# A change to a kernel

A Trainium2 kernel in Tile for eight cores. Each change is traced through the code before it is run; then its result is given, and at the end why.

## The inputs

From the reference program:

~~~python
D_MODEL = 1024
BATCH = 1
SEQ = 512
DEPTH = 1
CHUNK = 64
Q_BLOCK = 128
GLA_HEADS = 4
GLA_DK = 64
GLA_DV = 128
GLA_LOWRANK = 16
GLA_TAU = 16.0
FOX_HEADS = 8
FOX_HD = 64
D_FF = 2816
CONV_W = 3
EPS = 1e-6
GLA_WIDTH = GLA_HEADS * GLA_DV
FOX_WIDTH = FOX_HEADS * FOX_HD
IN_SPLITS = (GLA_HEADS * GLA_DK, GLA_HEADS * GLA_DK, GLA_WIDTH, GLA_WIDTH, GLA_LOWRANK,
             FOX_WIDTH, FOX_WIDTH, FOX_WIDTH, FOX_HEADS, D_MODEL, D_MODEL)
IN_COLS = sum(IN_SPLITS)
IN_OFFSETS = tuple(int(v) for v in np.cumsum(IN_SPLITS)[:-1])
kernel_name = 'hybrid_gla_fox_convffn_block'
_drawn_inputs = setup_float32
def setup_float32(seed: int = 0) -> dict:
    key = jax.random.key(0)
    ks = jax.random.split(key, 20)
    L = DEPTH
    nrm = jax.random.normal
    return {
        'x': nrm(ks[0], (BATCH, SEQ, D_MODEL), jnp.float32),
        'norm_mix_g': 1.0 + 0.02 * nrm(ks[1], (L, D_MODEL), jnp.float32),
        'w_in': nrm(ks[2], (L, D_MODEL, IN_COLS), jnp.float32) * D_MODEL ** -0.5,
        'gla_alpha_w2': nrm(ks[3], (L, GLA_LOWRANK, GLA_HEADS * GLA_DK), jnp.float32) * GLA_LOWRANK ** -0.5,
        'gla_alpha_b': 0.1 * nrm(ks[4], (L, GLA_HEADS * GLA_DK), jnp.float32),
        'gla_out_norm_g': 1.0 + 0.02 * nrm(ks[5], (L, GLA_WIDTH), jnp.float32),
        'fox_forget_b': 3.0 + nrm(ks[6], (L, FOX_HEADS), jnp.float32),
        'fox_q_norm_g': 1.0 + 0.02 * nrm(ks[7], (L, FOX_HD), jnp.float32),
        'fox_k_norm_g': 1.0 + 0.02 * nrm(ks[8], (L, FOX_HD), jnp.float32),
        'gate_b': 0.1 * nrm(ks[9], (L, 2, D_MODEL), jnp.float32),
        'w_gla_branch': nrm(ks[10], (L, GLA_WIDTH, D_MODEL), jnp.float32) * GLA_WIDTH ** -0.5,
        'w_fox_branch': nrm(ks[11], (L, FOX_WIDTH, D_MODEL), jnp.float32) * FOX_WIDTH ** -0.5,
        'w_out': nrm(ks[12], (L, D_MODEL, D_MODEL), jnp.float32) * D_MODEL ** -0.5,
        'norm_ffn_g': 1.0 + 0.02 * nrm(ks[13], (L, D_MODEL), jnp.float32),
        'w_up': nrm(ks[14], (L, D_MODEL, 2 * D_FF), jnp.float32) * D_MODEL ** -0.5,
        'conv_w': nrm(ks[15], (L, CONV_W, D_FF), jnp.float32) * CONV_W ** -0.5,
        'conv_b': 0.02 * nrm(ks[16], (L, D_FF), jnp.float32),
        'w_down': nrm(ks[17], (L, D_FF, D_MODEL), jnp.float32) * D_FF ** -0.5,
        'norm_final_g': 1.0 + 0.02 * nrm(ks[18], (D_MODEL,), jnp.float32),
    }
def setup_float32(seed=0):
    import zlib
    import numpy as np
    out = dict(_drawn_inputs(seed))
    spreads = {}
    factors = {'norm_mix_g': 3.38,
     'gla_alpha_b': 3.805,
     'gla_out_norm_g': 8.0,
     'fox_q_norm_g': 8.0,
     'fox_k_norm_g': 8.0,
     'gate_b': 3.737,
     'norm_ffn_g': 11.284,
     'conv_b': 16.702,
     'norm_final_g': 8.444}
    for name, (base, spread) in spreads.items():
        noise = np.random.default_rng([zlib.crc32(name.encode()), seed]).standard_normal(out[name].shape)
        drawn = base * np.exp(spread * noise) if base else spread * noise
        out[name] = __import__('jax').numpy.asarray(drawn.astype(out[name].dtype))
    for name, factor in factors.items():
        out[name] = (out[name] * factor).astype(out[name].dtype)
    return out
def setup_inputs():
    return {k: jnp.asarray(v).astype(jnp.bfloat16) for k, v in setup_float32(0).items()}
~~~

## The kernel

This version passes the check below.

~~~python
import numpy as np
from concourse import bass, mybir
from concourse.libnrt import CoreAddress, get_dma_mask_from_physical, logical_to_physical_core_id
from concourse.masks import make_identity
FP = mybir.dt.float32
BF = mybir.dt.bfloat16
U8 = mybir.dt.uint8
AF = mybir.ActivationFunctionType
ALU = mybir.AluOpType
ENG = mybir.EngineType
GROUPS = [list(range(8))]
ALL8 = ("core_a", "core_b", "hbm")
PAIRS = ("core_a", "core_b")
EPS = 1e-6
FT = (128, 128, 96)
def input_shard_spec():
    return {
        "x": (None, ALL8, None),
        "gla_alpha_w2": (None, None, PAIRS),
        "gla_alpha_b": (None, PAIRS),
        "gla_out_norm_g": (None, PAIRS),
        "fox_forget_b": (None, ALL8),
        "conv_w": (None, None, ALL8),
        "conv_b": (None, ALL8),
    }
def kernel(tc, ins, outs):
    nc = tc.nc
    out = outs[0]
    act = nc.scalar.activation
    vec = nc.vector
    pool = nc.gpsimd
    mm = nc.tensor.matmul
    ld = nc.sync.dma_start
    la = nc.scalar.dma_start
    with (
        tc.sbuf_pool(name="sb", bufs=1) as sb,
        tc.psum_pool(name="ps", bufs=8) as pp,
        tc.manual_schedule(engines={ENG.PE, ENG.SP, ENG.Pool, ENG.DVE, ENG.Activation}),
    ):
        def T(name, shape, dt=BF):
            return sb.tile(shape, dt, name=name)
        def F32(cols=512, parts=128):
            t = sb.tile([128, 512], FP, name="f32", tag="f32", bufs=11)
            return t[:parts, 0:cols]
        def PS(shape=(128, 512), dt=FP):
            return pp.tile(list(shape), dt, name="bank", tag="bank")
        evx = T("evx", [128, 2, 4, 8, 64])
        evgate = T("evgate", [128, 8, 2, 64])
        evg = T("evg", [128, 8, 64])
        evs = T("evs", [64, 8, 128])
        evf = T("evf", [128, 8, 64])
        evh = T("evh", [128, 4, 8, 2, 64])
        evhg = T("evhg", [128, 8, 512])
        evr = T("evr", [128, 8, 64], FP)
        evu = [T(f"evu{i}", [128, 8, 128]) for i in range(3)]
        fin = T("fin", [128, 8, 518], mybir.dt.uint16)
        outst = T("outst", [128, 4, 2, 512])
        wrm = T("wrm", [128, 512])
        vec.memset(wrm[:], 1.0)
        nc.scalar.preload_act_table_set("natural_log_exp_and_others")
        ident = T("ident", [128, 128])
        make_identity(nc, ident[:])
        xsl = T("xsl", [64, 1024])
        ld(out=xsl[:], in_=ins["x"][0])
        cg = T("cg", [8, 128])
        nc.scalar.dma_start(out=cg[:], in_=ins["norm_mix_g"].rearrange("o (k p) -> (o k) p", p=128))
        w2d = T("w2d", [17, 64])
        la(out=w2d[0:16, :], in_=ins["gla_alpha_w2"][0])
        la(out=w2d[16:17, :], in_=ins["gla_alpha_b"][0:1, :])
        pid = nc.sync.partition_id()
        hp = pid // 2
        wi = ins["w_in"][0].rearrange("(k p) c -> p k c", p=128)
        def wload(dst, off, n):
            return ld(out=dst, in_=wi[:, :, bass.ds(off, n)])
        col = lambda a: a.rearrange("o p -> p o")
        wglr = T("wglr", [128, 8, 16])
        wff = T("wff", [128, 8, 65])
        wgv = T("wgv", [128, 8, 128])
        wgqk = T("wgqk", [128, 8, 128])
        wfqk = T("wfqk", [128, 8, 128])
        wgr = T("wgr", [128, 8, 128])
        wgt = T("wgt", [128, 8, 256])
        c1 = T("c1", [128, 3])
        cgate = T("cgate", [128, 2])
        c2 = T("c2", [12, 128])
        c2a = T("c2a", [8, 128])
        pmask = T("pmask", [128, 3], FP)
        par = np.zeros((2, 128, 3), np.float32)
        par[0, 0:64, 0] = 1.0
        par[1, 64:128, 0] = 1.0
        par[0, :, 1] = 1.0
        par[1, :, 2] = 1.0
        ptab = nc.inline_tensor(par, name="parity")
        ld(out=wglr[:], in_=wi[:, :, 1536:1552])
        wload(wfqk[:, :, 0:64], pid * 64 + 1552, 64)
        wload(wfqk[:, :, 64:128], pid * 64 + 2064, 64)
        ld(out=c1[:, 0:1], in_=ins["fox_forget_b"][0:1, :].to_broadcast([128, 1]))
        ld(out=c1[0:64, 1:2], in_=col(ins["fox_q_norm_g"]))
        ld(out=c1[64:128, 1:2], in_=col(ins["fox_k_norm_g"]))
        ld(out=c1[:, 2:3], in_=col(ins["gla_out_norm_g"]))
        wfb = T("wfb", [128, 4, 1024])
        wgb = T("wgb", [128, 4, 1024])
        wo = T("wo", [128, 8, 1024])
        vec.memset(c2[:], 0.0)
        wu = T("wu", [128, 8, 2, 352])
        def load_rest(first):
            gated(wload(wff[:, :, 1:65], pid * 64 + 2576, 64), first)
            wload(wff[:, :, 0:1], pid + 3088, 1)
            wload(wgqk[:, :, 0:64], hp * 64, 64)
            wload(wgqk[:, :, 64:128], hp * 64 + 256, 64)
            wload(wgv[:], hp * 128 + 512, 128)
            ld(out=pmask[:], in_=ptab[bass.ds(pid % 2, 1), :, :].rearrange("o p f -> (o p) f"))
            wload(wgr[:], hp * 128 + 1024, 128)
            ld(out=cgate[:], in_=ins["gate_b"][0].rearrange("g c -> (g c)")[bass.ds(pid * 256, 256)].rearrange("(i p) -> p i", p=128))
            wload(wgt[:], pid * 256 + 3096, 256)
            ld(out=c2a[:], in_=ins["norm_ffn_g"].rearrange("o (k p) -> (o k) p", p=128))
            ld(out=wfb[:], in_=ins["w_fox_branch"][0].rearrange("(k p) c -> p k c", p=128))
            load_wgb(0)
            load_wgb(1)
        def load_wgb(h):
            return ld(out=wgb[:, 2 * h:2 * h + 2], in_=ins["w_gla_branch"][0].rearrange("(k p) c -> p k c", p=128)[:, 2 * h:2 * h + 2])
        def load_c2():
            for i in range(3):
                ld(out=c2[3 * i:3 + 3 * i, :FT[i]], in_=ins["conv_w"][0, :, i * 128:i * 128 + FT[i]])
                ld(out=c2[9 + i:10 + i, :FT[i]], in_=ins["conv_b"][:, i * 128:i * 128 + FT[i]])
        def load_wo(q):
            return ld(out=wo[:, 2 * q:2 * q + 2], in_=ins["w_out"][0].rearrange("(k p) c -> p k c", p=128)[:, 2 * q:2 * q + 2])
        def load_wu(j):
            wuv = ins["w_up"][0].rearrange("(k p) c -> p k c", p=128)
            return ld(out=wu[:, :, j, :], in_=wuv[:, :, bass.ds(pid * 352 + j * 2816, 352)])
        wd = T("wd", [128, 3, 8, 512])
        wdv = ins["w_down"][0].rearrange("(r f) c -> f r c", r=8)
        gz = T("gz", [128, 512])
        def load_gz():
            ld(out=gz[:], in_=ins["norm_final_g"].rearrange("(o c) -> o c", o=1)[:, bass.ds((pid % 2) * 512, 512)].to_broadcast([128, 512]))
        def gated(i, first):
            tc.add_manual_dep(i.ins, first.ins.name, mybir.DependencyInfo(mybir.DependencyClass.Sync, mybir.DependencyReason.DATA), reason="dma turn")
        def load_wd(i, first):
            gated(ld(out=wd[:FT[i], i], in_=wdv[i * 128:i * 128 + FT[i], :, bass.ds((pid % 2) * 512, 512)]), first)
        pc = T("pc", [128, 4], FP)
        vec.memset(pc[:, 0:1], EPS)
        vec.memset(pc[0:64, 1:2], 1.0)
        vec.memset(pc[64:128, 1:2], -1.0)
        vec.memset(pc[0:64, 2:3], float(np.log(0.125)))
        vec.memset(pc[64:128, 2:3], 0.0)
        epsc = pc[:, 0:1]
        ones = T("ones", [128, 128])
        vec.memset(ones[:], 1.0)
        blk2 = T("blk2", [128, 128])
        vec.memset(blk2[:], 0.0)
        vec.memset(blk2[0:64, 0:64], 1.0)
        vec.memset(blk2[64:128, 64:128], 1.0)
        zer = T("zer", [128, 128])
        vec.memset(zer[:], 0.0)
        scb = T("scb", [128, 2, 128])
        vec.memset(scb[:], 0.0)
        glrT = T("glrT", [17, 256])
        vec.memset(glrT[:], 1.0)
        gmf = T("gmf", [128, 128])
        pool.affine_select(gmf[:], blk2[:], [[1, 128]], ALU.is_ge, 0.0, base=0, channel_multiplier=-1)
        um = T("um", [128, 128])
        pool.affine_select(um[:], ones[:], [[1, 128]], ALU.is_ge, 0.0, base=0, channel_multiplier=-1)
        tri = T("tri", [128, 128])
        pool.affine_select(tri[:], zer[:], [[-1, 128]], ALU.is_ge, 1e30, base=0, channel_multiplier=1)
        ublk = T("ublk", [128, 128], FP)
        vec.tensor_scalar(ublk[:], gmf[:], -1.0 / 16, None, op0=ALU.mult)
        gm = T("gm", [128, 2, 128], U8)
        vec.tensor_copy(gm[:], gmf[:].unsqueeze(1).to_broadcast([128, 2, 128]))
        cgf = T("cgf", [128, 8], FP)
        c2f = T("c2f", [128, 12], FP)
        g2f = T("g2f", [128, 8], FP)
        s3 = lambda a: a.rearrange("p (s t) -> p s t", t=64)
        kb = lambda c: c.unsqueeze(2).to_broadcast([128, c.shape[1], 64])
        shared = [evx[:], evgate[:], evg[:], evs[:], evf[:], evh[:], evr[:], fin[:]] + [e[:] for e in evu]
        with (
            tc.collective(replica_groups=GROUPS, shared_outs=shared, sems=19) as cc,
        ):
            def bcast(i, dst, src, **kw):
                inc = cc.remote_dma_broadcast_einops(dst, src, remote_sem=cc.sems[i], **kw)
                cc.wait_inc(cc.sems[i], inc, acquire=[dst])
            def a2a(i, dst, src):
                bcast(i, dst, src, rearrange="R p S f -> S p R f")
            def ag(i, dst, src):
                bcast(i, dst, src, repeat="R p f -> S p R f")
            def warm(n, cols=512):
                p = PS()
                for _ in range(n):
                    mm(p[:, 0:cols], lhsT=wrm[:, 0:128], rhs=wrm[:, 0:cols], start=True, stop=True)
            warm(5)
            pcg = PS([128, 8], BF)
            nc.tensor.transpose(pcg[:], cg[:], ident[0:8, 0:8])
            warm(3)
            st = T("st", [64, 4], FP)
            junk = T("junk", [64, 2, 512])
            act(junk[:, 0], xsl[:, 0:512], AF.Square, accum_out=st[:, 0:1])
            vec.tensor_tensor_reduce(junk[:, 1], xsl[:, 512:1024], xsl[:, 512:1024], 1.0 / 1024, 0.0, ALU.mult, ALU.add, accum_out=st[:, 1:2])
            vec.tensor_scalar(st[:, 1:2], st[:, 1:2], 1.0, EPS, op0=ALU.mult, op1=ALU.add)
            act(st[:, 2:3], st[:, 0:1], AF.Ln, bias=st[:, 1:2], scale=1.0 / 1024)
            act(st[:, 3:4], st[:, 2:3], AF.Exp, scale=-0.5)
            dgx = T("dgx", [64, 2, 64])
            vec.tensor_scalar(dgx[:, 0], ident[0:64, 0:64], st[:, 3:4], None, op0=ALU.mult)
            vec.scalar_tensor_tensor(dgx[:, 1], ident[0:64, 0:64], st[:, 3:4], dgx[:, 0], op0=ALU.mult, op1=ALU.subtract)
            vec.tensor_copy(cgf[:], pcg[:])
            hs = T("hs", [128, 2, 4, 64])
            for h in range(2):
                pt = PS([128, 4, 64])
                for k in range(4):
                    for i in range(2):
                        mm(pt[:, k, :], lhsT=xsl[:, h * 512 + k * 128:h * 512 + (k + 1) * 128], rhs=dgx[:, i], start=(i == 0), stop=(i == 1))
                hs_op = vec.tensor_tensor(hs[:, h], pt[:], kb(cgf[:, 4 * h:4 * h + 4]), op=ALU.mult)
                for q in range(2):
                    bcast((0, 1, 17, 18)[2 * h + q], evx[:, h, 2 * q:2 * q + 2], hs[:, h, 2 * q:2 * q + 2], repeat="R p k t -> S p k R t")
            load_rest(hs_op)
            pdv = nc.vector.partition_id()
            half_dve = (pdv % 2) * 256
            res_dve = (pdv % 2) * 2048 + (pdv // 2) * 256
            pxs = PS([128, 8, 64], BF)
            for k in range(8):
                nc.tensor.transpose(pxs[:, k, :], xsl[:, k * 128:(k + 1) * 128], ident[0:64, 0:64])
            ppe = nc.tensor.partition_id()
            half_pe = (ppe % 2) * 256
            even_pe = (ppe // 2) * 256
            hk = lambda k: evx[:, k // 4, k % 4].rearrange("p r t -> p (r t)")
            hkt = lambda k, t: hk(k)[:, t * 128:(t + 1) * 128]
            warm(4)
            hx = lambda k: hk(k)[:, bass.ds(half_pe, 256)]
            hxt = lambda k, t: hk(k)[:, bass.ds(half_pe + t * 128, 128)]
            def part(p, w, c0, ks, half=False, n=128):
                for k in ks:
                    mm(p[:], lhsT=w[:, k, c0:c0 + n], rhs=hx(k) if half else hk(k), start=(k == 0), stop=(k == 7))
            def proj(w, c0=0, half=False):
                p = PS([128, 256 if half else 512])
                part(p, w, c0, range(8), half)
                return p
            pg = PS([16, 256])
            pfqk = PS()
            ptf = PS([128, 4, 65])
            def tmf(ks):
                for k in ks:
                    for t in range(4):
                        mm(ptf[:, t, :], lhsT=hkt(k, t), rhs=wff[:, k, :], start=(k == 0 and t == 0), stop=(k == 7), skip_group_check=True)
            for q in range(0, 8, 2):
                part(pg, wglr, 0, range(q, q + 2), True, 16)
                part(pfqk, wfqk, 0, range(q, q + 2))
            vec.tensor_copy(glrT[0:16, :], pg[:])
            pa = PS([128, 128])
            for t in range(2):
                mm(pa[:, t * 64:(t + 1) * 64], lhsT=glrT[:, t * 128:(t + 1) * 128], rhs=w2d[:], start=True, stop=True)
            ga = F32(128)
            gb = F32(128)
            fsq = T("fsq", [128, 512])
            act(fsq[:], pfqk[:], AF.Square)
            act(ga, pa[:], AF.Abs)
            vec.tensor_scalar(gb, pa[:], 0.0, None, op0=ALU.min)
            act(ga, ga, AF.Exp, scale=-1.0)
            act(ga, ga, AF.Ln, bias=1.0)
            c1f = T("c1f", [128, 3], FP)
            vec.tensor_copy(c1f[:], c1[:])
            vec.tensor_scalar(c1f[0:64, 1:2], c1f[0:64, 1:2], -0.125, None, op0=ALU.mult)
            fb, gqk, gout = c1f[:, 0:1], c1f[:, 1:2], c1f[:, 2:3]
            nla = T("nla", [128, 2, 2, 64], FP)
            dup = lambda a: a.rearrange("p (t d) -> p t d", d=64).unsqueeze(2).to_broadcast([128, 2, 2, 64])
            vec.tensor_tensor(nla[:], dup(ga), dup(gb), op=ALU.subtract)
            xs = T("xs", [128, 8, 64])
            vec.tensor_copy(xs[:], pxs[:])
            tmf(range(6))
            pss = PS()
            mm(pss[:], lhsT=blk2[:], rhs=fsq[:], start=True, stop=True)
            tmf(range(6, 8))
            ffc = T("ffc", [128, 4], FP)
            vec.tensor_scalar(ffc[:], ptf[:, :, 0], fb, None, op0=ALU.add)
            fr = F32()
            act(fr, pss[:], AF.Ln, bias=epsc, scale=1.0 / 64)
            act(fr, fr, AF.Exp, scale=-0.5)
            qT = T("qT", [64, 512])
            kT = T("kT", [64, 512])
            vec.scalar_tensor_tensor(kT[:], pfqk[64:128, :], gqk[64:128], fr[64:128, :], op0=ALU.mult, op1=ALU.mult)
            fl = T("fl", [128, 4, 4], FP)
            fh = T("fh", [128, 4])
            flo = T("flo", [128, 4])
            act(fl[:, 0, :], ffc[:], AF.Abs)
            act(fl[:, 1, :], fl[:, 0, :], AF.Exp, scale=-1.0)
            act(fl[:, 2, :], fl[:, 1, :], AF.Ln, bias=1.0)
            vec.scalar_tensor_tensor(fl[:, 3, :], ffc[:], 0.0, fl[:, 2, :], op0=ALU.min, op1=ALU.subtract)
            vec.tensor_copy(fh[:], fl[:, 3, :])
            vec.tensor_tensor(flo[:], fl[:, 3, :], fh[:], op=ALU.subtract)
            pcu = PS([128, 256])
            for t in range(2):
                mm(pcu[:, t * 128:(t + 1) * 128], lhsT=nla[:, t].rearrange("p e d -> p (e d)"), rhs=ublk[:],
                   start=True, stop=True)
            pgqk = proj(wgqk, half=True)
            ge = F32(256)
            act(ge, pcu[:], AF.Exp, scale=pc[:, 1:2], bias=pc[:, 2:3])
            gd = T("gd", [64, 4], FP)
            act(gd[:], pcu[0:64, :].rearrange("p (n l) -> p n l", l=64)[:, :, 63], AF.Exp)
            pcB = PS()
            pof = PS([128, 4])
            hl = (fh, flo)
            for j in range(4):
                for i, f in enumerate(hl):
                    mm(pcB[:, j * 128:(j + 1) * 128], lhsT=f[:, j:j + 1].to_broadcast([128, 128]), rhs=um[:], start=(i == 0), stop=(i == 1))
            n = 0
            for j in range(3):
                for f in hl:
                    mm(pof[:, j + 1:4], lhsT=ones[:], rhs=f[:, j:j + 1].to_broadcast([128, 3 - j]), start=(n == 0), stop=(n == 5), skip_group_check=True)
                    n += 1
            off = T("off", [128, 4], FP)
            vec.tensor_copy(off[:, 1:4], pof[:, 1:4])
            vec.scalar_tensor_tensor(qT[:], pfqk[0:64, :], gqk[0:64], fr[0:64, :], op0=ALU.mult, op1=ALU.mult)
            cB = F32()
            act(cB[:, 0:128], pcB[:, 0:128], AF.Copy)
            for j in range(1, 4):
                act(cB[:, j * 128:(j + 1) * 128], pcB[:, j * 128:(j + 1) * 128], AF.Identity, bias=off[:, j:j + 1])
            qe = T("qe", [64, 256])
            ke = T("ke", [64, 256])
            vec.tensor_tensor(ke[:], pgqk[64:128, :], ge[64:128, :], op=ALU.mult)
            vec.tensor_tensor(qe[:], pgqk[0:64, :], ge[0:64, :], op=ALU.mult)
            gP = T("gP", [64, 4], FP)
            qd = T("qd", [64, 3, 64])
            qP = T("qP", [64, 4, 64])
            q3 = qe[:].rearrange("p (n l) -> p n l", l=64)
            ptg = PS([128, 2, 128])
            for k in range(8):
                for t in range(2):
                    mm(ptg[:, t, :], lhsT=hxt(k, t), rhs=wgv[:, k, :], start=(k == 0 and t == 0), stop=(k == 7), skip_group_check=True)
            tmg = T("tmg", [128, 2, 128])
            fv = T("fv", [128, 4, 64])
            vd = T("vd", [128, 4, 2, 64])
            act(fv[:], ptf[:, :, 1:65], AF.Copy)
            act(tmg[:], ptg[:], AF.Copy)
            gbf = T("gbf", [128, 2], FP)
            sendgt = T("sendgt", [128, 8, 2, 64])
            gate_op = [None]
            def gate_1(i, p):
                e = F32()
                act(e, p[:], AF.Exp, scale=-1.0, bias=gbf[:, i:i + 1])
                return e
            def gate_2(e):
                act(e, e, AF.Ln, bias=1.0)
            def gate_3(i, e):
                gate_op[0] = act(sendgt[:, :, i, :], s3(e), AF.Exp, scale=-1.0)
            lg = [F32((t + 1) * 128) for t in range(4)]
            pm = [T(f"pm{t}", [128, (t + 1) * 128]) for t in range(4)]
            pT = [T(f"pT{t}", [128, t + 1, 128]) for t in range(4)]
            dg = [T(f"dg{t}", [128, 128]) for t in range(4)]
            fs = [T(f"fs{t}", [128, 4], FP) for t in range(4)]
            sp = [None] * 4
            def qk(t):
                w = (t + 1) * 128
                sp[t] = PS([128, w])
                mm(sp[t][:], lhsT=qT[:, t * 128:w], rhs=kT[:, 0:w], start=True, stop=False, skip_group_check=True)
                mm(sp[t][:, t * 128:w], lhsT=ident[:], rhs=tri[:], start=False, stop=True, skip_group_check=True)
            def logit(t):
                w = (t + 1) * 128
                vec.tensor_tensor_reduce(lg[t], sp[t][:], cB[:, 0:w], 1.0, 3e38, ALU.add, ALU.min, accum_out=fs[t][:, 0:1])
            def expo(t):
                act(pm[t][:], lg[t], AF.Exp, scale=-1.0, bias=fs[t][:, 0:1], accum_out=fs[t][:, 2:3])
            def diag(t, e=vec):
                vec.reciprocal(fs[t][:, 3:4], fs[t][:, 2:3])
                e.tensor_scalar(dg[t][:], ident[:], fs[t][:, 3:4], None, op0=ALU.mult)
            def ptrans(t, cp=None):
                q = PS([128, t + 1, 128])
                for j in range(t + 1):
                    mm(q[:, j, :], lhsT=pm[t][:, j * 128:(j + 1) * 128], rhs=dg[t][:], start=True, stop=True)
                if cp is None:
                    act(pT[t][:], q[:], AF.Copy)
                else:
                    vec.tensor_copy(pT[t][:], q[:])
            def pv(t):
                w = (t + 1) * 128
                for j in range(t + 1):
                    mm(poT[:, t * 128:w], lhsT=vd[:, j].rearrange("p a d -> p (a d)"), rhs=pT[t][:, j, :], start=(j == 0), stop=(j == t), skip_group_check=True)
            gv = lambda t, lo=0, hi=128: tmg[lo:hi, t, :]
            pool.tensor_copy(vd[:], fv[:].unsqueeze(2).to_broadcast([128, 4, 2, 64]))
            pool.tensor_copy(gP[:, 0:1], pmask[0:64, 2:3])
            for n in range(3):
                pool.tensor_tensor(gP[:, n + 1:n + 2], gP[:, n:n + 1], gd[:, n:n + 1], op=ALU.mult)
            sendg = T("sendg", [128, 2, 256])
            pool.memset(sendg[:], 0.0)
            pool.tensor_tensor(qP[:], q3, gP[:].unsqueeze(2).to_broadcast([64, 4, 64]), op=ALU.mult)
            pool.tensor_tensor(qd[:], q3[:, 1:4], gd[:, 0:3].unsqueeze(2).to_broadcast([64, 3, 64]), op=ALU.mult)
            qk(3)
            logit(3)
            expo(3)
            pkd = PS([128, 2, 64], BF)
            for t in range(2):
                nc.tensor.transpose(pkd[:, t, :], ke[:, t * 128:(t + 1) * 128], ident[0:64, 0:64])
            ket = T("ket", [128, 2, 64])
            vec.tensor_copy(ket[:], pkd[:])
            qk(2)
            logit(2)
            expo(2)
            qk(1)
            pkv = [PS([64, 2, 128]), PS([64, 2, 128])]
            for n in range(4):
                b = (n % 2) * 64
                mm(pkv[n % 2][:, n // 2, :], lhsT=ket[b:b + 64, n // 2, :], rhs=gv(n // 2, b, b + 64), start=True, stop=True)
            qk(0)
            psc = PS([128, 2, 128])
            for t in range(2):
                mm(psc[:, t, :], lhsT=ke[:, t * 128:(t + 1) * 128], rhs=qe[:, t * 128:(t + 1) * 128], start=True, stop=True)
            R = F32(512, 64).rearrange("p (n d) -> p n d", n=4)
            Rb = T("Rb", [64, 3, 128])
            sfin = T("sfin", [64, 128])
            vec.tensor_copy(R[:, 0, :], pkv[0][:, 0, :])
            logit(1)
            expo(1)
            pgr = proj(wgr, half=True)
            diag(3)
            ptrans(3)
            logit(0)
            expo(0)
            def rstep(n):
                vec.scalar_tensor_tensor(R[:, n + 1, :], R[:, n, :], gd[:, n:n + 1], pkv[(n + 1) % 2][:, (n + 1) // 2, :], op0=ALU.mult, op1=ALU.add)
            rstep(0)
            pgt0 = PS()
            part(pgt0, wgt, 0, range(2))
            diag(2)
            ptrans(2)
            rstep(1)
            rstep(2)
            sfin_op = vec.tensor_scalar(sfin[:], R[:, 3, :], gd[:, 3:4], None, op0=ALU.mult)
            ag(10, evs[:], sfin[:])
            gated(load_wo(0), sfin_op)
            diag(1)
            part(pgt0, wgt, 0, range(2, 4))
            poT = PS()
            pv(3)
            sl = F32(256)
            act(sl, pgr[:], AF.Exp, scale=-1.0)
            act(sl, sl, AF.Ln, bias=1.0)
            ptrans(1, vec)
            part(pgt0, wgt, 0, range(4, 5))
            diag(0)
            pool.tensor_copy(Rb[:], R[:, 0:3, :])
            ptrans(0, vec)
            vec.copy_predicated(scb[:], gm[:], psc[:])
            part(pgt0, wgt, 0, range(5, 6))
            pv(2)
            pv(1)
            pv(0)
            sendf = T("sendf", [128, 512])
            sendf_op = vec.tensor_scalar(sendf[:], poT[:], pmask[:, 0:1], None, op0=ALU.mult)
            a2a(2, evf[:], s3(sendf[:]))
            gated(load_wo(1), sendf_op)
            part(pgt0, wgt, 0, range(6, 8))
            vec.tensor_scalar(gbf[:], cgate[:], -1.0, None, op0=ALU.mult)
            pog = PS([128, 256])
            for t in range(2):
                mm(pog[:, t * 128:(t + 1) * 128], lhsT=gv(t), rhs=scb[:, t, :], start=(t == 0), stop=False, skip_group_check=True)
            for n in range(1, 4):
                mm(pog[:, n * 64:(n + 1) * 64], lhsT=Rb[:, n - 1, :], rhs=qd[:, n - 1, :], start=False, stop=False, skip_group_check=True)
            act(sl, sl, AF.Exp, scale=-1.0)
            vec.scalar_tensor_tensor(sl, pgr[:], gout, sl, op0=ALU.mult, op1=ALU.mult)
            mm(pog[:], lhsT=evs[:].rearrange("p r d -> p (r d)")[:, bass.ds(even_pe, 128)], rhs=qP[:].rearrange("p n l -> p (n l)"),
               start=False, stop=True, skip_group_check=True)
            ge0 = gate_1(0, pgt0)
            gsq = T("gsq", [128, 256])
            act(gsq[:], pog[:], AF.Square)
            vec.tensor_tensor(sl, pog[:], sl, op=ALU.mult)
            pgt1 = PS()
            part(pgt1, wgt, 128, range(1))
            pgs = PS([128, 256])
            mm(pgs[:], lhsT=ones[:], rhs=gsq[:], start=True, stop=True)
            part(pgt1, wgt, 128, range(1, 8))
            grs = F32(256)
            gate_2(ge0)
            act(grs, pgs[:], AF.Ln, bias=epsc, scale=1.0 / 128)
            act(grs, grs, AF.Exp, scale=-0.5)
            sendg_op = vec.tensor_tensor(sendg[:].rearrange("p a t -> p (a t)")[:, bass.ds(half_dve, 256)], sl, grs, op=ALU.mult)
            a2a(4, evg[:], sendg[:].rearrange("p a (s t) -> p (a s) t", t=64))
            gated(load_wo(2), sendg_op)
            gate_3(0, ge0)
            ge1 = gate_1(1, pgt1)
            gate_2(ge1)
            gate_3(1, ge1)
            a2a(3, evgate[:].rearrange("p r i t -> p r (i t)"), sendgt[:].rearrange("p s i t -> p s (i t)"))
            gated(load_wo(3), gate_op[0])
            load_wu(0)
            load_c2()
            load_gz()
            sgl = evgate[:, 0:4].rearrange("p r i t -> p (r i) t")
            sfx = evgate[:, 4:8].rearrange("p r i t -> p (r i) t")
            of = T("of", [128, 4, 64])
            vec.tensor_tensor(of[:], evf[:, 0::2, :], evf[:, 1::2, :], op=ALU.add)
            og = T("og", [128, 4, 64])
            og_op = vec.tensor_tensor(og[:], evg[:, 0::2, :], evg[:, 1::2, :], op=ALU.add)
            pg2 = PS([128, 8], BF)
            nc.tensor.transpose(pg2[:], c2a[:], ident[0:8, 0:8])
            vec.tensor_copy(g2f[:], pg2[:])
            psf = PS([128, 8, 64])
            for m in range(8):
                for j in range(4):
                    mm(psf[:, m, :], lhsT=wfb[:, j, m * 128:(m + 1) * 128], rhs=of[:, j, :], start=(j == 0), stop=(j == 3))
            y = T("y", [128, 8, 64])
            v3 = lambda a: a.rearrange("p (k t) -> p k t", t=64)
            yf = v3(F32())
            yg = v3(F32())
            warm(3)
            psg = [PS([128, 4, 64]), PS([128, 4, 64])]
            for h in range(2):
                for m in range(4):
                    for j in range(4):
                        mm(psg[h][:, m, :], lhsT=wgb[:, j, (4 * h + m) * 128:(4 * h + m + 1) * 128], rhs=og[:, j, :], start=(j == 0), stop=(j == 3))
            for h in range(2):
                hs_ = slice(4 * h, 4 * h + 4)
                vec.tensor_tensor(yf[:, hs_], psf[:, hs_], sfx[:, hs_], op=ALU.mult)
                vec.tensor_tensor(yg[:, hs_], psg[h][:], sgl[:, hs_], op=ALU.mult)
                (vec if h else pool).tensor_tensor(y[:, hs_], yf[:, hs_], yg[:, hs_], op=ALU.add)
            warm(4)
            px = [PS([128, 4, 64]), PS([128, 4, 64])]
            order = [(k, m) for k in range(4) for m in range(8)] + [(k, m) for h in range(2) for k in range(4, 8) for m in range(4 * h, 4 * h + 4)]
            for k, m in order:
                mm(px[m // 4][:, m % 4, :], lhsT=wo[:, k, m * 128:(m + 1) * 128], rhs=y[:, k, :],
                   start=(k == 0 and m % 4 == 0), stop=(k == 7), skip_group_check=True)
            xq = T("xq", [128, 8, 64])
            xb = T("xb", [128, 8, 64])
            pxq = PS([128, 64])
            for h in range(2):
                hs_ = slice(4 * h, 4 * h + 4)
                xb_op = vec.tensor_tensor(xb[:, hs_], px[h][:], xs[:, hs_], op=ALU.add)
                for q in (2 * h, 2 * h + 1):
                    ag((5, 9, 11, 16)[q], evh[:, q].rearrange("p r k t -> p r (k t)"), xb[:, 2 * q:2 * q + 2].rearrange("p k t -> p (k t)"))
                act(xq[:, hs_], xb[:, hs_], AF.Square)
                for k in range(4 * h, 4 * h + 4):
                    mm(pxq[:], lhsT=ones[:], rhs=xq[:, k, :], start=(k == 0), stop=(k == 7))
            xr = T("xr", [128, 64], FP)
            act(xr[:], pxq[:], AF.Ln, bias=epsc, scale=1.0 / 1024)
            last_exp = act(xr[:], xr[:], AF.Exp, scale=-0.5)
            ag(12, evr[:], xr[:])
            gated(load_wu(1), last_exp)
            load_wd(0, last_exp)
            load_wd(1, last_exp)
            rall = evr[:].rearrange("p r t -> p (r t)")
            nc.scalar.preload_act_table_set("gelu_apprx_tanh_and_others")
            warm(3)
            for k in range(8):
                vec.tensor_scalar(evhg[:, k].rearrange("p (r t) -> p r t", t=64), evh[:, k // 2, :, k % 2, :], g2f[:, k:k + 1], None, op0=ALU.mult)
            pu = {}
            def up(i, j, ks=range(8)):
                F = FT[i]
                if ks[0] == 0:
                    pu[i, j] = PS([F, 512])
                p = pu[i, j]
                for k in ks:
                    mm(p[:], lhsT=wu[:, k, j, i * 128:i * 128 + F], rhs=evhg[:, k], start=(k == 0), stop=(k == 7))
                return p[:]
            cs = [F32(512, F) for F in FT]
            ars = [F32(512, F) for F in FT]
            w = lambda i, j: c2f[:FT[i], 3 * i + j:1 + 3 * i + j]
            def scale(i, a):
                F = FT[i]
                vec.tensor_tensor(ars[i], a, rall[:F], op=ALU.mult)
                act(cs[i], ars[i], AF.Identity, scale=w(i, 2), bias=c2f[:F, 9 + i:10 + i])
            def conv(i):
                c, ar = cs[i], ars[i]
                vec.scalar_tensor_tensor(c[:, 1:], ar[:, 0:511], w(i, 1), c[:, 1:], op0=ALU.mult, op1=ALU.add)
                vec.scalar_tensor_tensor(c[:, 2:], ar[:, 0:510], w(i, 0), c[:, 2:], op0=ALU.mult, op1=ALU.add)
                act(c, c, AF.Gelu_apprx_tanh)
                pool.tensor_tensor(c, c, rall[:FT[i]], op=ALU.mult)
            def emit(i, v):
                F = FT[i]
                u = T(f"u{i}", [F, 4, 2, 128])
                q = lambda a: a.rearrange("p (a t) -> p a t", a=4)
                op = vec.tensor_tensor(u[:, :, 0, :], q(cs[i]), q(v), op=ALU.mult)
                vec.tensor_copy(u[:, :, 1, :], u[:, :, 0, :])
                a2a(6 + i, evu[i][:F], u[:].rearrange("p a b t -> p (a b) t"))
                if i == 0:
                    load_wd(2, op)
            for ks in (range(2), range(2, 4)):
                for i in range(2):
                    up(i, 0, ks)
            a0 = up(0, 0, range(4, 8))
            a1 = up(1, 0, range(4, 8))
            pc2 = PS([128, 12], BF)
            nc.tensor.transpose(pc2[:], c2[:], ident[0:12, 0:12])
            vec.tensor_copy(c2f[:], pc2[:])
            a2 = up(2, 0)
            scale(0, a0)
            conv(0)
            scale(1, a1)
            resT = T("resT", [128, 4, 2, 64])
            for q in range(2):
                vec.tensor_copy(resT[:, 2 * q:2 * q + 2].rearrange("p k a t -> p a k t"),
                                evh[:].rearrange("p q r k t -> p (q r k t)")[:, bass.ds(res_dve + q * 1024, 256)].rearrange("p (a k t) -> p a k t", a=2, k=2))
            v0 = up(0, 1)
            v1 = up(1, 1)
            conv(1)
            scale(2, a2)
            emit(0, v0)
            conv(2)
            emit(1, v1)
            emit(2, up(2, 1))
            nc.scalar.preload_act_table_set("natural_log_exp_and_others")
            SL = (slice(0, 256), slice(256, 384), slice(384, 512))
            pd = [PS([128, 256]), PS([128, 128]), PS([128, 128])]
            def down(i, c):
                F = FT[i]
                for r in range(8):
                    mm(pd[c][:], lhsT=evu[i][:F, r, :], rhs=wd[:F, i, r, SL[c]], start=(i == 0 and r == 0), stop=(i == 2 and r == 7), skip_group_check=True)
            for i in range(3):
                for c in range(3):
                    down(i, c)
                if i == 0:
                    for k in range(4):
                        c = max(0, k - 1)
                        o = (k % 2) * 128 if c == 0 else 0
                        mm(pd[c][:, o:o + 128], lhsT=resT[:, k].rearrange("p a t -> p (a t)"), rhs=ident[:],
                           start=False, stop=False, skip_group_check=True)
            zj = T("zj", [128, 512])
            zr = T("zr", [128, 8], FP)
            fz = lambda r, c: fin[:, r, c].bitcast(BF)
            def zsq(c):
                act(zj[:, SL[c]], pd[c][:], AF.Square, accum_out=fin[:, 0, 512 + 2 * c:514 + 2 * c].bitcast(FP))
            def zout(c):
                vec.tensor_tensor(fz(0, SL[c]), pd[c][:], gz[:, SL[c]], op=ALU.mult)
            zout(0)
            zsq(0)
            zout(1)
            zsq(1)
            zsq(2)
            zout(2)
            view = out[0].rearrange("(g p) f -> g p f", p=128)
            phys = lambda arm, r: logical_to_physical_core_id(arm.logical - arm.logical % 8 + r, arm.node_id_4)
            turns = ((1,), (2, 3), (4, 5, 6, 7))
            for arm in tc.SwitchCoreId([ENG.Pool, ENG.SP, ENG.Activation, ENG.DVE], n=128):
                rank = arm.logical % 8
                if rank:
                    dst = CoreAddress.from_physical(phys(arm, 0))
                    for part_ in (slice(0, 256), slice(256, 518)):
                        cc.remote_dma(fin[:, rank, part_], fin[:, 0, part_], remote_sem=cc.sems[13 + min(rank // 2, 2)], pid=dst.pnc, routing_id=dst.rid,
                                      dma_engine_mask=get_dma_mask_from_physical(arm.pa.phys, phys(arm, 0)))
                else:
                    for b, ranks in enumerate(turns):
                        inc = sum(2 * bin(get_dma_mask_from_physical(phys(arm, r), arm.pa.phys)).count("1") for r in ranks)
                        cc.wait_inc(cc.sems[13 + b], inc, acquire=[fin[:, r, :] for r in ranks])
                        gs = ((0,), (1,), (2, 3))[b]
                        n = len(gs)
                        bs = slice(gs[0], gs[0] + n)
                        vec.tensor_reduce(zr[:, bs], fin[:, 2 * gs[0]:2 * gs[0] + 2 * n, 512:518].bitcast(FP).rearrange("p (g r) c -> p g r c", g=n), axis=mybir.AxisListType.XY, op=ALU.add)
                        act(zr[:, bs], zr[:, bs], AF.Ln, bias=epsc, scale=1.0 / 1024)
                        act(zr[:, 4 + gs[0]:4 + gs[0] + n], zr[:, bs], AF.Exp, scale=-0.5)
                        for g in gs:
                            vec.tensor_scalar(outst[:, g], fz(slice(2 * g, 2 * g + 2), slice(0, 512)), zr[:, 4 + g:5 + g], None, op0=ALU.mult)
                            ld(out=view[g], in_=outst[:, g].rearrange("p h f -> p (h f)"))
~~~

## The check

Each version is built for the chip and then run in the instruction-level simulator with its race detector on. The run must end, and the outputs must be finite and agree with the reference within bounds. A version can fail by a data race, a semaphore race, a deadlock, NaN or inf, wrong values, a read of memory that it has not written, or a refusal by the build. The simulator fills memory that was never written with NaN and refuses most reads of bytes that still belong to an earlier tile. Tile gives a tile its slot at its first write; tiles of one tag take their slots in the order in which the code first writes them, while other ready work may be reordered; a deadlock over slots is found when the kernel is built. The race detector takes semaphore waits and drains, with what follows from them, as order. Queue order serves between TensorE's matmuls and transposes, except in the row-tile case below; on another engine it does not order a compute instruction's write after an earlier compute instruction's read, whatever the distance. It also counts as data races, when nothing orders them, two engines on one PSUM bank and 32-partition quadrant, reads included; two matmuls from different row tiles of one tiling mode into one bank and quadrant; and two Pool instructions in which different Q7 cores both read or both write the same 16 partitions, the cores being counted from each operand's start partition. A wait on an engine's compute instruction covers its earlier compute instructions. Most reads of SBUF or PSUM bytes last written under another tensor's name are refused, padding included.

## Change 1, to the kernel above

~~~diff
--- before.py
+++ after.py
@@ -116,7 +116,6 @@
             ld(out=c2a[:], in_=ins["norm_ffn_g"].rearrange("o (k p) -> (o k) p", p=128))
             ld(out=wfb[:], in_=ins["w_fox_branch"][0].rearrange("(k p) c -> p k c", p=128))
             load_wgb(0)
-            load_wgb(1)
         def load_wgb(h):
             return ld(out=wgb[:, 2 * h:2 * h + 2], in_=ins["w_gla_branch"][0].rearrange("(k p) c -> p k c", p=128)[:, 2 * h:2 * h + 2])
         def load_c2():
@@ -232,6 +231,10 @@
                 p = PS([128, 256 if half else 512])
                 part(p, w, c0, range(8), half)
                 return p
+            c1f = T("c1f", [128, 3], FP)
+            vec.tensor_copy(c1f[:], c1[:])
+            vec.tensor_scalar(c1f[0:64, 1:2], c1f[0:64, 1:2], -0.125, None, op0=ALU.mult)
+            fb, gqk, gout = c1f[:, 0:1], c1f[:, 1:2], c1f[:, 2:3]
             pg = PS([16, 256])
             pfqk = PS()
             ptf = PS([128, 4, 65])
@@ -254,41 +257,38 @@
             vec.tensor_scalar(gb, pa[:], 0.0, None, op0=ALU.min)
             act(ga, ga, AF.Exp, scale=-1.0)
             act(ga, ga, AF.Ln, bias=1.0)
-            c1f = T("c1f", [128, 3], FP)
-            vec.tensor_copy(c1f[:], c1[:])
-            vec.tensor_scalar(c1f[0:64, 1:2], c1f[0:64, 1:2], -0.125, None, op0=ALU.mult)
-            fb, gqk, gout = c1f[:, 0:1], c1f[:, 1:2], c1f[:, 2:3]
             nla = T("nla", [128, 2, 2, 64], FP)
             dup = lambda a: a.rearrange("p (t d) -> p t d", d=64).unsqueeze(2).to_broadcast([128, 2, 2, 64])
-            vec.tensor_tensor(nla[:], dup(ga), dup(gb), op=ALU.subtract)
-            xs = T("xs", [128, 8, 64])
-            vec.tensor_copy(xs[:], pxs[:])
             tmf(range(6))
             pss = PS()
             mm(pss[:], lhsT=blk2[:], rhs=fsq[:], start=True, stop=True)
             tmf(range(6, 8))
             ffc = T("ffc", [128, 4], FP)
+            vec.tensor_tensor(nla[:], dup(ga), dup(gb), op=ALU.subtract)
             vec.tensor_scalar(ffc[:], ptf[:, :, 0], fb, None, op0=ALU.add)
+            xs = T("xs", [128, 8, 64])
+            vec.tensor_copy(xs[:], pxs[:])
+            gbf = T("gbf", [128, 2], FP)
             fr = F32()
             act(fr, pss[:], AF.Ln, bias=epsc, scale=1.0 / 64)
-            act(fr, fr, AF.Exp, scale=-0.5)
-            qT = T("qT", [64, 512])
-            kT = T("kT", [64, 512])
-            vec.scalar_tensor_tensor(kT[:], pfqk[64:128, :], gqk[64:128], fr[64:128, :], op0=ALU.mult, op1=ALU.mult)
             fl = T("fl", [128, 4, 4], FP)
             fh = T("fh", [128, 4])
             flo = T("flo", [128, 4])
             act(fl[:, 0, :], ffc[:], AF.Abs)
             act(fl[:, 1, :], fl[:, 0, :], AF.Exp, scale=-1.0)
             act(fl[:, 2, :], fl[:, 1, :], AF.Ln, bias=1.0)
+            act(fr, fr, AF.Exp, scale=-0.5)
             vec.scalar_tensor_tensor(fl[:, 3, :], ffc[:], 0.0, fl[:, 2, :], op0=ALU.min, op1=ALU.subtract)
             vec.tensor_copy(fh[:], fl[:, 3, :])
             vec.tensor_tensor(flo[:], fl[:, 3, :], fh[:], op=ALU.subtract)
+            qT = T("qT", [64, 512])
+            kT = T("kT", [64, 512])
+            vec.scalar_tensor_tensor(kT[:], pfqk[64:128, :], gqk[64:128], fr[64:128, :], op0=ALU.mult, op1=ALU.mult)
+            pgqk = proj(wgqk, half=True)
             pcu = PS([128, 256])
             for t in range(2):
                 mm(pcu[:, t * 128:(t + 1) * 128], lhsT=nla[:, t].rearrange("p e d -> p (e d)"), rhs=ublk[:],
                    start=True, stop=True)
-            pgqk = proj(wgqk, half=True)
             ge = F32(256)
             act(ge, pcu[:], AF.Exp, scale=pc[:, 1:2], bias=pc[:, 2:3])
             gd = T("gd", [64, 4], FP)
@@ -305,8 +305,8 @@
                     mm(pof[:, j + 1:4], lhsT=ones[:], rhs=f[:, j:j + 1].to_broadcast([128, 3 - j]), start=(n == 0), stop=(n == 5), skip_group_check=True)
                     n += 1
             off = T("off", [128, 4], FP)
+            vec.scalar_tensor_tensor(qT[:], pfqk[0:64, :], gqk[0:64], fr[0:64, :], op0=ALU.mult, op1=ALU.mult)
             vec.tensor_copy(off[:, 1:4], pof[:, 1:4])
-            vec.scalar_tensor_tensor(qT[:], pfqk[0:64, :], gqk[0:64], fr[0:64, :], op0=ALU.mult, op1=ALU.mult)
             cB = F32()
             act(cB[:, 0:128], pcB[:, 0:128], AF.Copy)
             for j in range(1, 4):
@@ -314,21 +314,20 @@
             qe = T("qe", [64, 256])
             ke = T("ke", [64, 256])
             vec.tensor_tensor(ke[:], pgqk[64:128, :], ge[64:128, :], op=ALU.mult)
-            vec.tensor_tensor(qe[:], pgqk[0:64, :], ge[0:64, :], op=ALU.mult)
             gP = T("gP", [64, 4], FP)
             qd = T("qd", [64, 3, 64])
             qP = T("qP", [64, 4, 64])
             q3 = qe[:].rearrange("p (n l) -> p n l", l=64)
             ptg = PS([128, 2, 128])
-            for k in range(8):
-                for t in range(2):
-                    mm(ptg[:, t, :], lhsT=hxt(k, t), rhs=wgv[:, k, :], start=(k == 0 and t == 0), stop=(k == 7), skip_group_check=True)
+            def gval(ks):
+                for k in ks:
+                    for t in range(2):
+                        mm(ptg[:, t, :], lhsT=hxt(k, t), rhs=wgv[:, k, :], start=(k == 0 and t == 0), stop=(k == 7), skip_group_check=True)
+            gval(range(4))
             tmg = T("tmg", [128, 2, 128])
             fv = T("fv", [128, 4, 64])
             vd = T("vd", [128, 4, 2, 64])
             act(fv[:], ptf[:, :, 1:65], AF.Copy)
-            act(tmg[:], ptg[:], AF.Copy)
-            gbf = T("gbf", [128, 2], FP)
             sendgt = T("sendgt", [128, 8, 2, 64])
             gate_op = [None]
             def gate_1(i, p):
@@ -382,32 +381,37 @@
             qk(3)
             logit(3)
             expo(3)
+            qk(2)
+            gval(range(4, 8))
+            act(tmg[:], ptg[:], AF.Copy)
+            vec.tensor_tensor(qe[:], pgqk[0:64, :], ge[0:64, :], op=ALU.mult)
             pkd = PS([128, 2, 64], BF)
             for t in range(2):
                 nc.tensor.transpose(pkd[:, t, :], ke[:, t * 128:(t + 1) * 128], ident[0:64, 0:64])
+            logit(2)
+            expo(2)
             ket = T("ket", [128, 2, 64])
             vec.tensor_copy(ket[:], pkd[:])
-            qk(2)
-            logit(2)
-            expo(2)
             qk(1)
+            logit(1)
+            expo(1)
+            qk(0)
             pkv = [PS([64, 2, 128]), PS([64, 2, 128])]
             for n in range(4):
                 b = (n % 2) * 64
                 mm(pkv[n % 2][:, n // 2, :], lhsT=ket[b:b + 64, n // 2, :], rhs=gv(n // 2, b, b + 64), start=True, stop=True)
-            qk(0)
             psc = PS([128, 2, 128])
             for t in range(2):
                 mm(psc[:, t, :], lhsT=ke[:, t * 128:(t + 1) * 128], rhs=qe[:, t * 128:(t + 1) * 128], start=True, stop=True)
             R = F32(512, 64).rearrange("p (n d) -> p n d", n=4)
             Rb = T("Rb", [64, 3, 128])
             sfin = T("sfin", [64, 128])
+            diag(3)
             vec.tensor_copy(R[:, 0, :], pkv[0][:, 0, :])
-            logit(1)
-            expo(1)
-            pgr = proj(wgr, half=True)
-            diag(3)
+            pgr = PS([128, 256])
+            part(pgr, wgr, 0, range(2), True)
             ptrans(3)
+            part(pgr, wgr, 0, range(2, 8), True)
             logit(0)
             expo(0)
             def rstep(n):
@@ -419,10 +423,13 @@
             ptrans(2)
             rstep(1)
             rstep(2)
+            vec.tensor_scalar(gbf[:], cgate[:], -1.0, None, op0=ALU.mult)
             sfin_op = vec.tensor_scalar(sfin[:], R[:, 3, :], gd[:, 3:4], None, op0=ALU.mult)
             ag(10, evs[:], sfin[:])
-            gated(load_wo(0), sfin_op)
+            gated(load_wgb(1), sfin_op)
+            load_wo(0)
             diag(1)
+            diag(0)
             part(pgt0, wgt, 0, range(2, 4))
             poT = PS()
             pv(3)
@@ -431,7 +438,6 @@
             act(sl, sl, AF.Ln, bias=1.0)
             ptrans(1, vec)
             part(pgt0, wgt, 0, range(4, 5))
-            diag(0)
             pool.tensor_copy(Rb[:], R[:, 0:3, :])
             ptrans(0, vec)
             vec.copy_predicated(scb[:], gm[:], psc[:])
@@ -444,7 +450,6 @@
             a2a(2, evf[:], s3(sendf[:]))
             gated(load_wo(1), sendf_op)
             part(pgt0, wgt, 0, range(6, 8))
-            vec.tensor_scalar(gbf[:], cgate[:], -1.0, None, op0=ALU.mult)
             pog = PS([128, 256])
             for t in range(2):
                 mm(pog[:, t * 128:(t + 1) * 128], lhsT=gv(t), rhs=scb[:, t, :], start=(t == 0), stop=False, skip_group_check=True)
@@ -459,10 +464,10 @@
             act(gsq[:], pog[:], AF.Square)
             vec.tensor_tensor(sl, pog[:], sl, op=ALU.mult)
             pgt1 = PS()
-            part(pgt1, wgt, 128, range(1))
+            part(pgt1, wgt, 128, range(4))
             pgs = PS([128, 256])
             mm(pgs[:], lhsT=ones[:], rhs=gsq[:], start=True, stop=True)
-            part(pgt1, wgt, 128, range(1, 8))
+            part(pgt1, wgt, 128, range(4, 8))
             grs = F32(256)
             gate_2(ge0)
             act(grs, pgs[:], AF.Ln, bias=epsc, scale=1.0 / 128)
@@ -470,8 +475,8 @@
             sendg_op = vec.tensor_tensor(sendg[:].rearrange("p a t -> p (a t)")[:, bass.ds(half_dve, 256)], sl, grs, op=ALU.mult)
             a2a(4, evg[:], sendg[:].rearrange("p a (s t) -> p (a s) t", t=64))
             gated(load_wo(2), sendg_op)
+            ge1 = gate_1(1, pgt1)
             gate_3(0, ge0)
-            ge1 = gate_1(1, pgt1)
             gate_2(ge1)
             gate_3(1, ge1)
             a2a(3, evgate[:].rearrange("p r i t -> p r (i t)"), sendgt[:].rearrange("p s i t -> p s (i t)"))
@@ -506,7 +511,7 @@
                 hs_ = slice(4 * h, 4 * h + 4)
                 vec.tensor_tensor(yf[:, hs_], psf[:, hs_], sfx[:, hs_], op=ALU.mult)
                 vec.tensor_tensor(yg[:, hs_], psg[h][:], sgl[:, hs_], op=ALU.mult)
-                (vec if h else pool).tensor_tensor(y[:, hs_], yf[:, hs_], yg[:, hs_], op=ALU.add)
+                vec.tensor_tensor(y[:, hs_], yf[:, hs_], yg[:, hs_], op=ALU.add)
             warm(4)
             px = [PS([128, 4, 64]), PS([128, 4, 64])]
             order = [(k, m) for k in range(4) for m in range(8)] + [(k, m) for h in range(2) for k in range(4, 8) for m in range(4 * h, 4 * h + 4)]
@@ -533,7 +538,10 @@
             load_wd(1, last_exp)
             rall = evr[:].rearrange("p r t -> p (r t)")
             nc.scalar.preload_act_table_set("gelu_apprx_tanh_and_others")
-            warm(3)
+            pc2 = PS([128, 12], BF)
+            nc.tensor.transpose(pc2[:], c2[:], ident[0:12, 0:12])
+            vec.tensor_copy(c2f[:], pc2[:])
+            warm(2)
             for k in range(8):
                 vec.tensor_scalar(evhg[:, k].rearrange("p (r t) -> p r t", t=64), evh[:, k // 2, :, k % 2, :], g2f[:, k:k + 1], None, op0=ALU.mult)
             pu = {}
@@ -572,21 +580,18 @@
                     up(i, 0, ks)
             a0 = up(0, 0, range(4, 8))
             a1 = up(1, 0, range(4, 8))
-            pc2 = PS([128, 12], BF)
-            nc.tensor.transpose(pc2[:], c2[:], ident[0:12, 0:12])
-            vec.tensor_copy(c2f[:], pc2[:])
             a2 = up(2, 0)
             scale(0, a0)
+            scale(1, a1)
             conv(0)
-            scale(1, a1)
+            v0 = up(0, 1)
+            v1 = up(1, 1)
+            conv(1)
+            scale(2, a2)
             resT = T("resT", [128, 4, 2, 64])
             for q in range(2):
                 vec.tensor_copy(resT[:, 2 * q:2 * q + 2].rearrange("p k a t -> p a k t"),
                                 evh[:].rearrange("p q r k t -> p (q r k t)")[:, bass.ds(res_dve + q * 1024, 256)].rearrange("p (a k t) -> p a k t", a=2, k=2))
-            v0 = up(0, 1)
-            v1 = up(1, 1)
-            conv(1)
-            scale(2, a2)
             emit(0, v0)
             conv(2)
             emit(1, v1)
~~~

### Trace

Step 1. Hunks in order.
- `load_wgb(1)` leaves `load_rest`; the SP queue and `wgb[:, 2:4]` are touched.
- `c1f` and its two DVE writes move ahead of `pg`.
- The DVE orders of `nla`, `xs`, `fr`, `fl` and `kT` change; `gbf` is declared earlier; `pgqk` is projected before `pcu`.
- The `qT` multiply moves ahead of the `off` copy.
- The `qe` write is removed after `ke`; the `ptg` loop becomes `gval(ks)`, with k 0 to 3 issued there; the `tmg` copy is removed there.
- After `expo(3)`: `qk(2)`, `gval(range(4, 8))`, `tmg`, `qe`, `pkd`, `logit(2)`, `ket`, `qk(1)`, `logit(1)`, `qk(0)`, `pkv`. `pgr` is split around `ptrans(3)`; `diag(3)` goes before `R`.
- The `gbf` write moves up; `load_wgb(1)` is gated on `sfin_op`, and `load_wo(0)` follows it ungated; `diag(0)` moves up.
- `pgt1` splits at 4; `gate_1(1)` precedes `gate_3(0)`; the `y` add is all on DVE.
- `pc2` and `c2f` move before `warm(2)`; `scale(1)` precedes `conv(0)`; `resT` moves later.

Step 2. DMA hunk. `load_wgb` returns the `ld` result, and `gated` takes `i.ins`, so the call is legal. Does anything read `wgb[:, 2:4]` before it is loaded? The only reader is the `psg` loop, far below `gated(load_wgb(1), sfin_op)`. Could SP waiting on `sfin_op` starve DVE? `sfin` needs `wgqk`, `wgv`, `gd` and `pkv`, all of whose loads were queued on SP earlier in `load_rest`. No cycle. `load_wo(0)` writes the fresh `wo[:, 0:2]`, so no order is needed for it.

Step 3. `c1f` early. Its sources are `c1[:, 0:1]`, both halves of `c1[:, 1:2]`, and `c1[:, 2:3]`: 128 rows of three columns, all loaded before `load_rest`. The copy precedes the in-place `-0.125` on the same DVE tile, and readers `fb`, `gqk`, `gout` come later. Closed.

Step 4. Reordered `fr`, `fl`, `kT`. `fr` is written by Ln, then Exp in place, and `kT` follows the Exp. `fl[:, 3, :]` reads `ffc` and `fl[:, 2, :]`, both written above. `nla` still precedes the `pcu` matmuls that take it as `lhsT`. `xs` is read at the residual add only, and `pxs` is still read before its bank is needed again. `gbf` is written before `gate_1(0, pgt0)`, from `cgate` loaded in `load_rest`.

Step 5. PSUM slots, eight of tag `bank`, by first write: 1 warm, 2 `pcg`, 3 warm, 4 and 5 `pt`, 6 `pxs`, 7 warm, 8 `pg`, 9 `pfqk`, 10 `pa`, 11 `ptf`, 12 `pss`, 13 `pgqk`, 14 `pcu`, 15 `pcB`, 16 `pof`, 17 `ptg`, 18 `sp3`, 19 `sp2`, 20 `pkd`, 21 `sp1`, 22 `sp0`, 23 and 24 `pkv`, 25 `psc`, 26 `pgr`, 27 `ptrans(3)`, 28 `pgt0`.
Is any tile n first written before the last access of tile n-8? 17 against 9: `qT` is written above `gval(range(4))`. 19 against 11: `fv` is above. 21 against 13: `qe` is above `qk(1)`. 25 against 17: `tmg` is above `psc`. 27 against 19: `logit(2)` is above. Live at 27 are `sp0`, `pkv` twice, `psc`, `pgr` and itself, six in all.
Late: 45 `pc2` against 37 `psf`, 47 `up(0, 0)` against 39 `psg[0]`, 53 `pd[0]` against 45; all of those readers come earlier. No cycle.

Step 6. Accumulation in the split groups. `ptg` has `start` only at k=0, t=0; that clears the bank's bits, so t=1 at k=0 overwrites, k=1 to 7 add, and the intervening matmuls write other banks. The Trainium skill's PSUM page ties the clearing to the bank of the `first_mm` output, so `sp3` and `sp2` cannot disturb it. `pgr` starts at k=0 and stops at k=7 with `half=True` in both calls. The values hold.

Step 7. The moved `qe`. Who reads `qe`, and where? `q3 = qe[:].rearrange("p (n l) -> p n l", l=64)` is a view made before the write, which is harmless by itself. Its readers are `pool.tensor_tensor(qP[:], q3, gP[:].unsqueeze(2)...)` and `pool.tensor_tensor(qd[:], q3[:, 1:4], ...)`. Those two lines stand just above `qk(3)`, after the `sendg` memset.
Did the diff move them? The hunk ending at the `gate_1` definition covers old lines 314 to 334 and new 314 to 333, an offset of -1. The next hunk begins at old 382, new 381, again -1, with `qk(3)` as context. Nothing between was altered, so the Pool lines stay above `qk(3)`.
The only write of `qe` is now `vec.tensor_tensor(qe[:], pgqk[0:64, :], ge[0:64, :], op=ALU.mult)`, after `qk(3)`, `logit(3)`, `expo(3)`, `qk(2)`, `gval(range(4, 8))` and the `tmg` copy.

Step 8. Can the dependency tracking turn that round? Tile derives read-after-write from accesses already traced. When `qP` is traced, `qe` has no writer, so Pool gets no wait on DVE for it; the later DVE write instead becomes a write after those reads and is held behind them. Every schedule therefore has Pool reading `qe`'s 64 by 256 elements before anything has been put there. The tile is made once, outside any loop, so no earlier trip fills it. At the read it has not even had the first write that gives it a slot. This fails on any timing.

Step 9. Remaining places. `ke` stays above its transposes. `psc` reads `qe` after the new write. `f32` first writes run `ga`, `gb`, `fr`, `ge`, `cB`, `lg3`, `lg2`, `lg1`, `R`, `lg0`, `sl`, then `ge0` on `ga`'s slot; `ge`'s late reader `qe` still precedes `yf`, the eleventh first write after `ge`'s. `gate_3(0)` after `gate_1(1)` uses a separate tile. `c2f` is written after `load_c2` and before `scale`. `resT` is still ahead of the `down` matmuls. No further fault appears.

Step 10. Weighing. The one fault is certain and early: `qP`, then `qd`, read the unwritten `qe`. NaN reaching `qP` and the output would be its consequence, and a complaint at build time about an unplaced tile is possible, but the root and first event is the read of bytes nobody has written. The forecast is a refusal for an uninitialised read.

Verdict before the run: it reads memory that it has not written, or goes out of bounds (chance of passing: 2 in 100).

### Result

The version read memory that it had not written, or went out of bounds.

~~~text
concourse.bass_interp.WorkerFailure: Worker process crashed during simulation: 1 (exit code 1), 2 (exit code 1), 3 (exit code 1), 4 (exit code 1), 5 (exit code 1), 6 (exit code 1), 7 (exit code 1), 8 (exit code 1)
Worker 1 raised RuntimeError: Attempt to read data for sbuf tensor qe_406 (id: 78) accessed memory that's uninitialized
(The other workers' errors are in this exception's `raised`, and on stderr.)
~~~

## Trying a fix

Step 7 found it: `qe_406` is the [64, 256] tile `qe`, whose only write now follows its Pool readers `qP` and `qd`. A repair must put write before reads. Moving both readers below the new write keeps the DVE order that the change chose.

~~~diff
--- before.py
+++ after.py
@@ -377,6 +377,4 @@
             sendg = T("sendg", [128, 2, 256])
             pool.memset(sendg[:], 0.0)
-            pool.tensor_tensor(qP[:], q3, gP[:].unsqueeze(2).to_broadcast([64, 4, 64]), op=ALU.mult)
-            pool.tensor_tensor(qd[:], q3[:, 1:4], gd[:, 0:3].unsqueeze(2).to_broadcast([64, 3, 64]), op=ALU.mult)
             qk(3)
             logit(3)
@@ -386,4 +384,6 @@
             act(tmg[:], ptg[:], AF.Copy)
             vec.tensor_tensor(qe[:], pgqk[0:64, :], ge[0:64, :], op=ALU.mult)
+            pool.tensor_tensor(qP[:], q3, gP[:].unsqueeze(2).to_broadcast([64, 4, 64]), op=ALU.mult)
+            pool.tensor_tensor(qd[:], q3[:, 1:4], gd[:, 0:3].unsqueeze(2).to_broadcast([64, 3, 64]), op=ALU.mult)
             pkd = PS([128, 2, 64], BF)
             for t in range(2):
~~~

Both Pool reads are now traced after the DVE write of `qe`, so they wait for it. `gP` and `gd` are complete by then, and the `pog` matmuls, the only readers of `qP` and `qd`, come much later. No PSUM tile or `f32` tile is added or moved, so the slot order of both tags stays. `Rb` remains later on Pool. The remaining risk is a second fault in the large reordering that the crash hid; a recount of slots shows none. Chance of passing: 92 in 100.

The patched version passed the check.

The pass confirms that the two Pool reads were the fault, and that no other fault in the reordering stops this check; the patched version was not run on a chip. The patch cures the fault with no order beyond the data's own. It gives up only the earlier place of `qP` and `qd` in the code, and keeps the late `qe`. Putting the `qe` multiply back directly after `ke` is another place to mend, untested here.

## Why change 1 failed

The rule comes from the check's statement: a version can fail by a read of memory that it has not written. In the passing kernel the `qe` multiply stood directly after the `ke` multiply, above both Pool lines, and that placement protected them.

A chip would be harmed too, by the code itself (not run): whatever bytes `qe` held would reach `pog` through `qP` and `qd`, with nothing to make them right later.

The trace in hindsight. The forecast was right, and by the real cause. Step 7 decided it: the hunk offsets show that the Pool lines stayed above `qk(3)` while the `qe` write moved below. Step 8 added why no wait arises.

A false detail is in step 1: "The DVE orders of `nla`, `xs`, `fr`, `fl` and `kT` change". `fr` is written only by `act`, on the Activation engine, and its Exp moved there. Nothing rested on this. Step 2 has another: not all loads behind `sfin` were queued on SP in `load_rest`, since `gd` rests on `wglr`, queued on SP before `load_rest`, and on `w2d`, loaded by `la` on the Activation queue. Neither load waits for `sfin_op`, so "No cycle" stands. The recounted numbers of step 5 (PSUM tiles 1 to 28, then 45, 47 and 53) and the eleven `f32` first writes of step 9 hold.

Step 10 left open a complaint at build time or NaN in the output; the result settles both, since the build finished and the simulator stopped at the read. Step 9 found no further fault, and the pass of the patched version agrees.

To carry over. When a change moves a tile's only write later in a traced kernel, look up every reader of that tile, on any engine, including readers through a renamed view such as `q3`, and check that each is still issued below the write.
